# A change to a kernel

A Trainium2 kernel in raw Bass. Each change is traced through the code before it is run; then its result is given, and at the end why.

## The inputs

From the reference program:

~~~python
D_MODEL = 1024
BATCH = 1
SEQ = 512
DEPTH = 1
D_MIX = D_MODEL
ATTN_HEAD_DIM = 64
ATTN_HEADS = (D_MIX // 2) // ATTN_HEAD_DIM
ATTN_KV_HEADS = 2
ATTN_WIDTH = ATTN_HEADS * ATTN_HEAD_DIM
ATTN_KV_WIDTH = ATTN_KV_HEADS * ATTN_HEAD_DIM
WINDOW = 128
BLOCK = 128
ROPE_THETA = 10000.0
GLA_HEADS = 4
GLA_WIDTH = D_MIX - ATTN_WIDTH
GLA_DV = GLA_WIDTH // GLA_HEADS
GLA_DK = GLA_DV // 2
GLA_QK_WIDTH = GLA_HEADS * GLA_DK
GLA_GATE_RANK = 16
GLA_GATE_TAU = 16.0
GLA_CHUNK = 64
D_FF = 2816
PLE_DIM = 256
EPS = 1e-6
IN_SIZES = (ATTN_WIDTH, ATTN_KV_WIDTH, ATTN_KV_WIDTH,
            GLA_QK_WIDTH, GLA_QK_WIDTH, GLA_WIDTH, GLA_GATE_RANK, GLA_WIDTH)
D_IN = sum(IN_SIZES)
DEPTH_2 = 2
MEM_LEN = 256
BLOCK_Q = 128
CONV_W = 3
CONV_CH = D_MODEL // 2
DIFF_HEADS = 4
DIFF_HEAD_DIM = 64
DIFF_V_DIM = 2 * DIFF_HEAD_DIM
DIFF_QK = DIFF_HEADS * 2 * DIFF_HEAD_DIM
DIFF_WIDTH = DIFF_HEADS * DIFF_V_DIM
EVEN_IN = 3 * CONV_CH + 2 * DIFF_QK + DIFF_WIDTH
SB_HEADS = 16
def setup_inputs(seed=0):
    out = dict(first_inputs(seed))
    for name, value in second_inputs(seed + 1).items():
        if name != "x":
            out[name + "_2"] = value
    return out
def setup_inputs(seed=0):
    import zlib
    import numpy as np
    out = dict(_drawn_inputs(seed))
    spreads = {}
    factors = {'q_norm': 8.0,
     'k_norm': 7.386,
     'attn_sinks': 8.0,
     'ple_gate_norm': 4.704,
     'norm_xattn_2': 8.0,
     'norm_mem_2': 8.0,
     'norm_ffn_2': 3.997,
     'even_q_gain_2': 7.149,
     'even_k_gain_2': 7.4,
     'even_subln_2': 6.174,
     'x_q_gain_2': 8.0,
     'x_k_gain_2': 8.0}
    for name, (base, spread) in spreads.items():
        noise = np.random.default_rng([zlib.crc32(name.encode()), seed]).standard_normal(out[name].shape)
        drawn = base * np.exp(spread * noise) if base else spread * noise
        out[name] = __import__('jax').numpy.asarray(drawn.astype(out[name].dtype))
    for name, factor in factors.items():
        out[name] = (out[name] * factor).astype(out[name].dtype)
    return out
~~~

## The kernel

This version passes the check below. Parts that the changes do not touch are left out, as marked.

~~~python
from contextlib import ExitStack
import concourse.bass as bass
import numpy as np
from concourse import mybir
P = 128
SEQ = 512
D = 1024
KT = D // P
DFF = 2816
FT = DFF // P
EPS = 1e-6
NEG = -1e30
TILES = 16
SLAB = TILES * P
NB = SEQ // P
MEM = 256
# ... lines 17 to 21 left out
GROUPS = [8, 8, 6]
DOWN = KT // 2
MLP_SLABS = sum(GROUPS) + DOWN * len(GROUPS)
MIX1_SLABS = 10
MIX1_FIRST = 6
EVEN_SLABS = 12
EVEN_FIRST = 6
# ... lines 29 to 31 left out
AT_MIX1 = AT_MLP1 + MLP_SLABS
AT_MLP2 = AT_MIX1 + MIX1_SLABS + DOWN
AT_PLE = AT_MLP2 + MLP_SLABS
AT_EVEN = AT_PLE + 1 + DOWN
# ... lines 36 to 44 left out
OFF = [0, 4 * P, 7 * P, 9 * P]
# ... lines 46 to 49 left out
CROSS_ITEMS = [(h, half) for h in range(4) for half in range(2)]
STICK_ITEMS = 16 * NB
STICK_DEPTH = 4
SOFTPLUS_LINEAR = 30.0
Z_BANKS = [4, 5, 6, 7, 0, 1]
OP_SLIDE = 2 * KT
# ... lines 56 to 61 stand in the diff
        out[name] = at
# ... lines 63 to 73 left out
    def done(self, sem):
        k = sem.name
        self.n[k] = self.n.get(k, 0) + 1
        self.eng.wait_ge(sem, self.i * self.per.get(k, 0) + self.n[k])
# ... lines 78 to 85 left out
def build(nc, wstream, gains, conv_w, lam_in, base, rope, later, gla_masks, alibi, gate_up,
          x_in, p_in, mem_in, out):
    ctx = ExitStack()
    with ctx:
        def sb(name, shape, dt=FP32, scope=ctx):
            return scope.enter_context(nc.sbuf_tensor(name, shape, dt))
        def sem(name):
            return ctx.enter_context(nc.semaphore(name))
# ... lines 94 to 97 left out
        op_hi = sb("op_hi", [P, KT, SEQ], FP32R)
        op_lo = sb("op_lo", [P, KT, SEQ], FP32R)
# ... lines 100 to 104 left out
        ident, ones, halves = cbase[:, 0, :], cbase[:, 1, :], cbase[:, 2, :]
# ... lines 106 to 112 stand in the diff
        sums = sb("sums", [P, SEQ])
# ... lines 114 to 116 left out
        def gcol(name, k=0, n=1):
            return g_sb[:, GAIN[name] + k:GAIN[name] + k + n]
# ... lines 119 to 135 left out
                m1_q = sb("m1_q", [P, 4, SEQ], FP32, t)
# ... lines 137 to 153 left out
                gl_end = sb("gl_end", [P, 2, NB], FP32, t)
# ... lines 155 to 160 stand in the diff
            ev_k = sb("ev_k", [P, 4, SEQ], FP32, s)
# ... lines 162 to 184 left out
        ps = ctx.enter_context(nc.psum_tensor("ps", [P, 8, SEQ], FP32))
# ... lines 186 to 188 left out
        slab_done = sem("slab_done")
        acc_free = sem("acc_free")
# ... lines 191 to 196 stand in the diff
        scaled_ready = sem("scaled_ready")
# ... lines 198 to 200 left out
        xsq_ready = sem("xsq_ready")
        xsq_used = sem("xsq_used")
        sums_summed = sem("sums_summed")
        rs_x_ready = sem("rs_x_ready")
        tile_ready = sem("tile_ready")
        sq_ready = sem("sq_ready")
        sq_summed = sem("sq_summed")
        rs_ready = sem("rs_ready")
        rs_used = sem("rs_used")
        v_step = sem("v_step")
        a_step = sem("a_step")
        s_ready = sem("s_ready")
        m_ready = sem("m_ready")
        e_ready = sem("e_ready")
# ... lines 215 to 220 left out
        slide_copied = sem("slide_copied")
# ... lines 222 to 239 left out
        emb_done = sem("emb_done")
# ... lines 241 to 257 left out
        aux = {k: sem("landed_" + k) for k in
# ... lines 259 to 264 stand in the diff
            if AT_EVEN + EVEN_FIRST <= c < AT_EVEN + EVEN_SLABS:
                return 2
            return 2 * (c % 2)
        def acc(c, j):
            return ps[:, pair_of(c) + j, :]
        def acc_rows(c):
            b = pair_of(c)
            return ps[:, b:b + 2, :].rearrange("p b (r n) -> p (b r) n", r=2)
# ... lines 273 to 327 left out
        def _(pe):
            n = {"op": 0, "h": 0, "sq": 0, "job": 0, "rot": 0, "it": 0, "xsq": 0, "norm": 0}
            mm_ = nc.tensor.matmul
            def start_slab(c, off=0):
# ... lines 332 to 338 stand in the diff
                        pe.wait_ge(wait[0], wait[1] + (k + 1))
                    for j in range(2):
                        o, w = acc(c, j)[:, 0:cols], slice((j * kt + k) * P, (j * kt + k + 1) * P)
# ... lines 342 to 347 stand in the diff
                wh = w_hi[:, c % 4, :].rearrange("p (k n) -> p k n", k=KT)
                wl = w_lo[:, c % 4, :].rearrange("p (k n) -> p k n", k=KT)
                for r in range(rows // P):
                    o = acc_rows(c)[:, r, :]
                    for k in range(KT):
                        xh, xl = hi[:, k, r * P:(r + 1) * P], lo[:, k, r * P:(r + 1) * P]
                        mm_(o, xh, wh[:, k, :], start=(k == 0), stop=False)
# ... lines 355 to 363 stand in the diff
                        start=(k == 0), stop=(k == tiles - 1)).then_inc(sq_summed, 1)
                    n["sq"] += 1
                n["job"] += 1
            def sum_rows(cols=SEQ, columns=True):
                n["xsq"] += KT
                pe.wait_ge(xsq_used, n["xsq"])
                if n["norm"]:
                    pe.wait_ge(rs_x_ready, n["norm"])
                if n["job"]:
                    pe.wait_ge(rs_ready, n["job"])
                mm = mm_(ps[:, SS, 0:cols], ones, sums[:, 0:cols], start=True, stop=True)
                if columns:
                    for b in range(cols // P):
                        mm = mm_(ps[:, 5, b:b + 1], sums[:, b * P:(b + 1) * P], ones[:, 0:1],
                                 start=True, stop=True)
                mm.then_inc(sums_summed, 1)
                n["norm"] += 1
            def mlp(at):
                def up(c, off=0, wait=None):
                    to_features(c, off, wait=wait)
                def down(c, size, off, h):
                    for d in range(DOWN):
                        to_features(c + d, off, h_hi, h_lo, size, wait=(h_ready, h) if d == 0 else None)
                up(at, wait=(op_ready, n["op"]))
                sum_rows(columns=False)
                with pe.Fori(0, 2) as i:
                    for f in range(1, 8):
                        up(at + f, 12 * i)
                    down(at + 8, 8, 12 * i, 8 * i + n["h"])
                    up(at + 12, 12 * i)
                for f in range(1, GROUPS[2]):
                    up(at + 24 + f)
                down(at + 24 + GROUPS[2], GROUPS[2], 0, n["h"] + 16)
                n["op"] += KT
# ... lines 398 to 428 stand in the diff
                pe.wait_ge(rs_used, n["job"])
                pe.wait_ge(acc_free, slabs + 2)
# ... lines 431 to 477 left out
            to_features(c + 4)
            rotate(m1_k[:], job + 4)
# ... lines 480 to 485 stand in the diff
            n["op"] += KT
            def slide_scores(i, t, b):
                lo = max(b - 1, 0) * P
                w = (b + 1) * P - lo
# ... lines 490 to 500 stand in the diff
                w = 2 if b else 1
                if b == 0 and t >= 1:
                    pe.wait_ge(slide_copied, t)
# ... lines 504 to 511 left out
            pe.wait_ge(ident_ready, 1)
# ... lines 513 to 519 stand in the diff
                    pe.wait_ge(gl_qk_ready, l)
# ... lines 521 to 577 left out
            for o in range(KT):
                if o >= 2:
                    pe.wait_ge(tile_ready, TILES_PLE + o - 1)
                for k in range(2):
                    w = slice((o * 2 + k) * P, (o * 2 + k + 1) * P)
                    mm_(acc(c, o % 2), w_hi[:, c % 4, w], pl_hi[:, k, :], start=(k == 0), stop=False)
# ... lines 584 to 592 stand in the diff
                if d == 0:
                    sum_rows()
# ... lines 595 to 608 left out
            def diff_out(it, h, b):
                if b == 0 and h >= 1:
                    pe.wait_ge(tile_ready, TILES_DIFF + h)
                for a in range(b + 1):
                    mm = mm_(ps[:, 1, b * P:(b + 1) * P], ev_v[:, a, h * P:(h + 1) * P],
# ... lines 614 to 621 stand in the diff
                sum_squares(1)
            project(AT_EVEN + EVEN_SLABS)
            def cross(at, layer):
                keys, values = KEYS(at), 2 - KEYS(at)
                def out_bank(h, d):
                    return values + 1 if d == 0 else (keys + 1 if h < 3 else values)
                def project_keys(h):
# ... lines 629 to 632 left out
                    for k in range(KT):
                        if h == 0:
                            pe.wait_ge(mem_ready, KT * layer + k + 1)
                        for j in range(2):
# ... lines 637 to 640 left out
                                skip_group_check=True)
# ... lines 642 to 653 stand in the diff
                            mm_(o, xh, wh[:, k, :], start=(k == 0), stop=False)
                            mm_(o, xl, wh[:, k, :], start=False, stop=False)
                            mm = mm_(o, xh, wl[:, k, :], start=False, stop=(k == KT - 1))
                    mm.then_inc(slab_done, 1)
                for d in range(4):
# ... lines 659 to 673 stand in the diff
                        h, half = CROSS_ITEMS[i]
                        if half == 0:
                            pe.wait_ge(rs_used, n["job"])
                        if i >= 2:
                            pe.wait_ge(e_ready, i0 + i - 1)
# ... lines 679 to 757 left out
            N = STICK_ITEMS
# ... lines 759 to 767 left out
            mlp(AT_CONV1)
# ... lines 769 to 775 stand in the diff
                    return
                act.wait_ge(w_landed[c % 2], 16 * half + 16 * (c // 2 + 1))
                if c >= 4:
                    act.wait_ge(slab_done, off + (c - 3))
                elif c == 3:
                    act.wait_ge(slab_done, off + 1)
                f_(w_hi[:, c % 4, :], w_raw[:, c % 2, :], ACT.Copy).then_inc(w_hi_ready, 1)
# ... lines 783 to 791 left out
            def square_made(src, slab=None):
                if slab is not None:
                    act.wait_ge(acc_free, slab + 3)
                else:
# ... lines 796 to 809 stand in the diff
                    act.wait_ge(xsq_used, n["xsq"] - 1)
                f_(sq[:, n["xsq"] % 2, 0:src.shape[1]], src, ACT.Square).then_inc(xsq_ready, 1)
                n["xsq"] += 1
            def norm_x(name, at, early, update=None):
                def high_part(k):
                    f_(op_hi[:, k, :], x[:, k, :], ACT.Copy, scale=gcol(name, k)).then_inc(op_hi_ready, 1)
                def updated(k):
                    if at:
                        act.wait_ge(acc_free, at - DOWN + k // 2 + 3)
                    else:
# ... lines 820 to 834 stand in the diff
                for k in range(KT - 2, KT):
                    square_sum(x[:, k, :])
            def inverse_rms_x(row=rs_x, columns=rs_col[:, 0:NB]):
                n["norm"] += 1
                act.wait_ge(sums_summed, n["norm"])
                pairs = [(row[:], ps[:, SS, 0:row.shape[1]])]
                if columns is not None:
                    pairs.append((columns, ps[:, 5, 0:columns.shape[1]]))
                for dst, src in pairs:
                    f_(dst, src, ACT.Ln, bias=gcol("eps"), scale=1.0 / D).then_inc(a_step, 1)
                    done(a_step)
                for dst, _ in pairs:
                    ins = f_(dst, dst, ACT.Exp, scale=-0.5)
                ins.then_inc(rs_x_ready, 1)
# ... lines 849 to 900 left out
            def attention(N, exps, copies, c, between):
                i0 = n["it"]
                for i in range(N + 1):
                    if i < N:
# ... lines 905 to 912 stand in the diff
            act.wait_ge(gains_landed, 16)
            norm_x("ffn1", 0, True)
# ... lines 915 to 948 left out
            f_(sp, sp, ACT.Ln, bias=1.0).then_inc(soft_ready, 1)
            def slide_exps(it, i):
                t, b = SLIDE_ITEMS[i]
# ... lines 952 to 958 stand in the diff
            act.wait_ge(op_ready, OP_SLIDE + 4)
# ... lines 960 to 976 left out
            mlp(AT_MLP2)
# ... lines 978 to 986 stand in the diff
                    f_(pl_g[:, j, :], pl_g[:, j, :], ACT.Sigmoid).then_inc(gated, 1)
            for d in range(DOWN - 1):
# ... lines 989 to 1010 left out
            f_(stat[:, 12:14], stat[:, 12:14], ACT.Exp).then_inc(lam_exps, 1)
            act.wait_ge(bias_ready, 1)
# ... lines 1013 to 1019 stand in the diff
            for d in range(DOWN):
                high(AT_EVEN + EVEN_SLABS + d + 3)
            def cross(at, layer):
# ... lines 1023 to 1026 left out
                act.wait_ge(aux[f"mem{layer}"], 16)
                for k in range(KT):
                    if layer == 0:
# ... lines 1030 to 1042 stand in the diff
                        square_made(cr_k[:, 2 * h + k, :], at + 4 + 2 * h)
# ... lines 1044 to 1080 left out
            N = STICK_ITEMS
# ... lines 1082 to 1111 left out
        def _(dve):
# ... lines 1113 to 1119 stand in the diff
                done(v_step)
                v.tensor_tensor(lo, src, hi.bitcast(FP32), ALU.subtract).then_inc(signal, 1)
                done(signal)
            def operand(k, src):
                cut(src, op_hi[:, k, :], op_lo[:, k, :], op_ready)
# ... lines 1125 to 1131 stand in the diff
                    n["job"] += 1
                else:
                    ins.then_inc(v_step, 1)
                    done(v_step)
            def low_part(name, k):
                n["x_op"] += 1
                n["op"] += 1
                dve.wait_ge(op_hi_ready, n["x_op"])
                v.scalar_tensor_tensor(op_lo[:, k, :], x[:, k, :], gcol(name, k), op_hi[:, k, :].bitcast(FP32),
                                       ALU.mult, ALU.subtract).then_inc(op_ready, 1)
                done(op_ready)
            def add_squares(k, cols=SEQ):
                src = sq[:, n["xsq"] % 2, 0:cols]
# ... lines 1145 to 1161 stand in the diff
            def use_rs_x():
                n["norm"] += 1
                dve.wait_ge(rs_x_ready, n["norm"])
            def rs_rows(rows, n_cols, c0=0):
                return rs_col[:, c0:c0 + rows].unsqueeze(2).to_broadcast([P, rows, n_cols])
            def head_norm(tiles, gains_, cols=SEQ):
                for i, (tile, g) in enumerate(zip(tiles, gains_)):
                    apply(tile, tile, g, cols, last=(i == len(tiles) - 1))
            def onto_x(c, d, off=0, half=1.0):
                dve.wait_ge(slab_done, off + (c + 1))
                for j in range(2):
                    ins = v.scalar_tensor_tensor(x[:, 2 * d + j, :], acc(c, j), half, x[:, 2 * d + j, :],
                                                 ALU.mult, ALU.add)
                    if j:
                        ins.then_inc(acc_free, 1)
                        done(acc_free)
                    else:
                        ins.then_inc(v_step, 1)
                        done(v_step)
            def keep(c, dsts, scale=None):
                dve.wait_ge(slab_done, c + 1)
                for j, dst in enumerate(dsts):
# ... lines 1184 to 1186 left out
                    else:
                        ins = v.scalar_tensor_tensor(dst, acc(c, j), scale, rs_x[:], ALU.mult, ALU.mult)
# ... lines 1189 to 1191 left out
                    else:
                        ins.then_inc(v_step, 1)
                        done(v_step)
            def keep_rows(c, dst, cols=256):
# ... lines 1196 to 1210 stand in the diff
                        v.tensor_tensor(u_buf[:, 0, :], acc(c, 0), rs_x[:], ALU.mult).then_inc(scaled_ready, 1)
                        done(scaled_ready)
                        v.tensor_tensor(u_buf[:, 1, :], acc(c, 1), rs_x[:], ALU.mult).then_inc(acc_free, 1)
# ... lines 1214 to 1253 left out
                for f in range(1, GROUPS[2]):
# ... lines 1255 to 1261 stand in the diff
                mx, negm = stat[:, st:st + 2], stat[:, st + 2:st + 4]
# ... lines 1263 to 1270 left out
            def probabilities(it, s, width, sinks=False, lam=None):
# ... lines 1272 to 1285 left out
                else:
                    v.tensor_scalar(r[:, 1:2], r[:, 1:2], lam, None, ALU.mult).then_inc(v_step, 1)
                    done(v_step)
                    v.tensor_scalar(a, a, r[:, 0:1], None, ALU.mult).then_inc(v_step, 1)
# ... lines 1290 to 1296 stand in the diff
                        maxs(i0 + i, i)
                    if 1 <= i <= N:
# ... lines 1299 to 1313 stand in the diff
            cos, sin = m1_c[:, 0:SEQ], m1_c[:, SEQ:2 * SEQ]
# ... lines 1315 to 1366 left out
            def slide_between(k):
                if k < 2:
                    keep(c + 6 + k, [m1_gog[:, 2 * k, :], m1_gog[:, 2 * k + 1, :]])
                elif k == 2:
# ... lines 1371 to 1389 stand in the diff
                                       gl_e[:], ALU.mult)
            def gl_decays(l):
                half, size = 1 << (l - 1), 1 << l
# ... lines 1393 to 1405 left out
            def gl_masked(l):
                for bp in range(2):
                    dve.wait_ge(gl_p_ready, 2 * l + bp + 1)
                    if l >= 1:
                        dve.wait_ge(gl_pv_done, 2 * (l - 1) + bp + 1)
                    raw = ps[:, 4 + 2 * bp:6 + 2 * bp, :].rearrange("p c (a n) -> p (c a) n", n=P)
                    v.tensor_tensor(gl_a[:, bp, :, :], raw, spread(gl_mask[:, l, :], 8),
                                    ALU.mult).then_inc(gl_a_ready, 1)
                    done(gl_a_ready)
# ... lines 1415 to 1418 left out
            dve.wait_ge(gl_p_ready, 2 * (LEVELS + 1))
            blocks = b_flat.rearrange("p (a n) -> p a n", n=P)
# ... lines 1421 to 1426 stand in the diff
            v.tensor_tensor(gl_e[:].rearrange("p (a n) -> p a n", n=P), ends.to_broadcast([P, 2 * NB, P]),
                            blocks, ALU.subtract).then_inc(gl_e_ready, 1)
            done(gl_e_ready)
            dve.wait_ge(gl_x_ready, LEVELS + 2)
            gl_mul(gl_k, m1_gk).then_inc(gl_qk_ready, 1)
# ... lines 1432 to 1438 stand in the diff
            done(gl_s_ready)
            for b in range(2, NB):
                dve.wait_ge(gl_s_ready, b - 1)
                for t in range(2):
                    ins = v.scalar_tensor_tensor(gl_state[:, b, t, :], gl_state[:, b - 1, t, :],
# ... lines 1444 to 1459 left out
            for h in range(4):
# ... lines 1461 to 1464 left out
                operand(4 + h, tmp[:])
            update_and_norm(AT_MIX1 + MIX1_SLABS, "ffn2")
# ... lines 1467 to 1482 stand in the diff
                dve.wait_ge(slab_done, c + 1)
                for j in range(2):
                    v.tensor_tensor(pl_g[:, j, :], acc(c, j), rs_x[:], ALU.mult).then_inc(gate_scaled, 1)
# ... lines 1486 to 1491 stand in the diff
                    ins = v.tensor_tensor(x[:, k, :], x[:, k, :], tmp[:], ALU.add)
                    if j:
                        ins.then_inc(acc_free, 1)
# ... lines 1495 to 1558 left out
            v.tensor_scalar(stat[:, 15:16], gcol("subln"), 1.0 - LAM0, None, ALU.mult).then_inc(v_step, 1)
            done(v_step)
# ... lines 1561 to 1571 stand in the diff
                    dve.wait_ge(pv_ready, it + 1)
                    v.tensor_copy(ev_q[:, h, :], ps[:, 1, :]).then_inc(tile_ready, 1)
                    done(tile_ready)
# ... lines 1575 to 1581 stand in the diff
                operand(4 + h, tmp[:])
            update_and_norm(AT_EVEN + EVEN_SLABS, "x0")
            def cross(at, layer):
# ... lines 1585 to 1606 left out
                def norm_keys(h):
                    head_norm([cr_k[:, 2 * h + k, :] for k in range(2)], [gcol(f"xk{layer}", k) for k in range(2)],
                              MEM)
# ... lines 1610 to 1615 left out
                if layer == 0:
# ... lines 1617 to 1624 stand in the diff
                    if i < N:
# ... lines 1626 to 1662 left out
            N = STICK_ITEMS
# ... lines 1664 to 1703 left out
    kt = w.shape[0] // P
# ... lines 1705 to 1730 left out
    for size in GROUPS:
# ... lines 1732 to 1754 left out
        size, half = 1 << l, 1 << (l - 1)
# ... lines 1756 to 1769 left out
    slabs = _mlp(i["ffn1_w_gate"][0], i["ffn1_w_up"][0], i["ffn1_w_down"][0])
# ... lines 1771 to 1798 left out
    cols = {
        "ffn1": bp(i["ffn1_norm"][0]), "mix": bp(i["mix_norm"][0]), "ffn2": bp(i["ffn2_norm"][0]),
        "ple_gate": bp(i["ple_gate_norm"][0]), "ple": bp(i["ple_norm"][0]),
        "q": bp(twice(i["q_norm"][0])), "k": bp(twice(i["k_norm"][0])), "gate_b": bp(i["gla_b_gate"][0]),
        "gla_out": bp(i["gla_out_norm"][0]), "eq": bp(twice(i["even_q_gain_2"][0])),
        "ek": bp(twice(i["even_k_gain_2"][0])), "subln": bp(i["even_subln_2"][0]),
# ... lines 1805 to 1841 left out
~~~

## The check

Each version is built for the chip and then run in the instruction-level simulator with its race detector on. The run must end, and the outputs must be finite and agree with the reference within bounds. A version can fail by a data race, a semaphore race, a deadlock, NaN or inf, wrong values, a read of memory that it has not written, or a refusal by the build. The simulator fills memory that was never written with NaN and refuses most reads of bytes that still belong to an earlier tile. The race detector takes semaphore waits and drains, with what follows from them, as order. Queue order serves between TensorE's matmuls and transposes, except in the row-tile case below; on another engine it does not order a compute instruction's write after an earlier compute instruction's read, whatever the distance. It also counts as data races, when nothing orders them, two engines on one PSUM bank and 32-partition quadrant, reads included; two matmuls from different row tiles of one tiling mode into one bank and quadrant; and two Pool instructions in which different Q7 cores both read or both write the same 16 partitions, the cores being counted from each operand's start partition. A wait on an engine's compute instruction covers its earlier compute instructions. Most reads of SBUF or PSUM bytes last written under another tensor's name are refused, padding included.

## Change 1, to the kernel above

~~~diff
--- before.py
+++ after.py
@@ -56,6 +56,13 @@
 TILES_PLE = 4
 TILES_DIFF = TILES_PLE + KT - 1
 LEVELS = 7
+def spread_quarters(slabs, steps):
+    at = {}
+    for q in range(4 * slabs):
+        at.setdefault(q * steps // (4 * slabs), []).append(q)
+    return at, {i: q // 4 for i, qs in at.items() for q in qs if q % 4 == 3}
+SLIDE_QUARTERS, SLIDE_ENDS = spread_quarters(MIX1_SLABS - MIX1_FIRST, 14)
+DIFF_QUARTERS, DIFF_ENDS = spread_quarters(EVEN_SLABS - EVEN_FIRST, 14)
 def column_map(sizes):
     at, out = 0, {}
     for name, n in sizes:
@@ -106,7 +113,7 @@
         g_sb = sb("g_sb", [P, GAINS])
         stat = sb("stat", [P, 32])
         sq = sb("sq", [P, 2, SEQ])
-        rs = sb("rs", [P, SEQ])
+        rs = sb("rs", [P, 2, SEQ])
         rs_x = sb("rs_x", [P, SEQ])
         rs_mem = sb("rs_mem", [P, MEM])
         rs_col = sb("rs_col", [P, 8])
@@ -155,6 +162,7 @@
         with ExitStack() as s:
             pl_e = sb("pl_e", [P, KT, SEQ], FP32, s)
             pl_g = sb("pl_g", [P, 2, SEQ], FP32, s)
+            rs_emb = sb("rs_emb", [P, SEQ], FP32, s)
         with ExitStack() as s:
             ev_y = sb("ev_y", [P, 4, SEQ], FP32, s)
             ev_q = sb("ev_q", [P, 4, SEQ], FP32, s)
@@ -191,6 +199,7 @@
         x_landed = [sem(f"x_landed{q}") for q in range(4)]
         base_landed = sem("base_landed")
         gains_landed = sem("gains_landed")
+        op_used = sem("op_used")
         op_hi_ready = sem("op_hi_ready")
         op_ready = sem("op_ready")
         h_ready = sem("h_ready")
@@ -259,6 +268,7 @@
                ["m1_c", "gup", "gl_mask", "p", "bias", "lam", "mem0", "mem1", "taps0", "taps1", "od_mask"]}
         out_written = sem("out_written")
         SS = 4
+        JOB_BANKS = [4, 7]
         def pair_of(c):
             if AT_MIX1 + MIX1_FIRST <= c < AT_MIX1 + MIX1_SLABS:
                 return 0
@@ -332,7 +342,7 @@
                 pe.wait_ge(w_ready, off + (c + 1))
                 same = pair_of(c) == pair_of(c - 1)
                 pe.wait_ge(acc_free, off + (c + (2 if same else 1)))
-            def to_features(c, off=0, hi=op_hi, lo=op_lo, kt=KT, cols=SEQ, wait=None):
+            def to_features(c, off=0, hi=op_hi, lo=op_lo, kt=KT, cols=SEQ, wait=None, last=False):
                 start_slab(c, off)
                 for k in range(kt):
                     if wait is not None:
@@ -342,6 +352,8 @@
                         mm_(o, w_hi[:, c % 4, w], hi[:, k, 0:cols], start=(k == 0), stop=False)
                         mm_(o, w_hi[:, c % 4, w], lo[:, k, 0:cols], start=False, stop=False)
                         mm = mm_(o, w_lo[:, c % 4, w], hi[:, k, 0:cols], start=False, stop=(k == kt - 1))
+                    if last and k < kt - 1:
+                        mm.then_inc(op_used, 1)
                 mm.then_inc(slab_done, 1)
             def to_positions(c, hi=op_hi, lo=op_lo, rows=SEQ):
                 start_slab(c)
@@ -355,9 +367,10 @@
                         mm_(o, xl, wh[:, k, :], start=False, stop=False)
                         mm = mm_(o, xh, wl[:, k, :], start=False, stop=(k == KT - 1))
                 mm.then_inc(slab_done, 1)
-            def sum_squares(tiles, mat=ones, cols=SEQ, bank=SS):
-                if n["job"] >= 1:
-                    pe.wait_ge(rs_ready, n["job"])
+            def sum_squares(tiles, mat=ones, cols=SEQ, bank=None):
+                if n["job"] >= 2:
+                    pe.wait_ge(rs_ready, n["job"] - 1)
+                bank = JOB_BANKS[n["job"] % 2] if bank is None else bank
                 for k in range(tiles):
                     pe.wait_ge(sq_ready, n["sq"] + 1)
                     mm_(ps[:, bank, 0:cols], mat, sq[:, n["sq"] % 2, 0:cols],
@@ -398,31 +411,31 @@
                 n["h"] += FT
             def project(at):
                 for d in range(DOWN):
-                    to_features(at + d, wait=(op_ready, n["op"]) if d == 0 else None)
+                    to_features(at + d, wait=(op_ready, n["op"]) if d == 0 else None, last=(d == DOWN - 1))
                 n["op"] += KT
-            def half_features(c, j):
-                if j == 0:
+            def quarter_features(c, q):
+                if q == 0:
                     start_slab(c)
-                for k in range(KT):
+                j = q // 2
+                for k in range(KT // 2 * (q % 2), KT // 2 * (q % 2 + 1)):
                     w = slice((j * KT + k) * P, (j * KT + k + 1) * P)
                     mm_(acc(c, j), w_hi[:, c % 4, w], op_hi[:, k, :], start=(k == 0), stop=False)
                     mm_(acc(c, j), w_hi[:, c % 4, w], op_lo[:, k, :], start=False, stop=False)
                     mm = mm_(acc(c, j), w_lo[:, c % 4, w], op_hi[:, k, :], start=False, stop=(k == KT - 1))
-                if j:
+                if q == 3:
                     mm.then_inc(slab_done, 1)
-            def half_positions(c, half):
-                if half == 0:
+            def quarter_positions(c, r):
+                if r == 0:
                     start_slab(c)
                 wh = w_hi[:, c % 4, :].rearrange("p (k n) -> p k n", k=KT)
                 wl = w_lo[:, c % 4, :].rearrange("p (k n) -> p k n", k=KT)
-                for r in (2 * half, 2 * half + 1):
-                    o = acc_rows(c)[:, r, :]
-                    for k in range(KT):
-                        xh, xl = op_hi[:, k, r * P:(r + 1) * P], op_lo[:, k, r * P:(r + 1) * P]
-                        mm_(o, xh, wh[:, k, :], start=(k == 0), stop=False)
-                        mm_(o, xl, wh[:, k, :], start=False, stop=False)
-                        mm = mm_(o, xh, wl[:, k, :], start=False, stop=(k == KT - 1))
-                if half:
+                o = acc_rows(c)[:, r, :]
+                for k in range(KT):
+                    xh, xl = op_hi[:, k, r * P:(r + 1) * P], op_lo[:, k, r * P:(r + 1) * P]
+                    mm_(o, xh, wh[:, k, :], start=(k == 0), stop=False)
+                    mm_(o, xl, wh[:, k, :], start=False, stop=False)
+                    mm = mm_(o, xh, wl[:, k, :], start=False, stop=(k == KT - 1))
+                if r == 3:
                     mm.then_inc(slab_done, 1)
             def attention(slabs, items, score_parts, p_blocks, outputs, turn_banks, between):
                 i0, N, T = n["it"], len(items), len(turn_banks)
@@ -480,6 +493,8 @@
             pe.wait_ge(aux["gup"], 16)
             pe.wait_ge(acc_free, c + 2 + 3)
             for t in range(2):
+                if t:
+                    pe.wait_ge(rs_ready, n["job"])
                 mm = mm_(ps[:, 6 + t, :], m1_gup[:, t, :], m1_glr[:], start=True, stop=True)
             mm.then_inc(gate_ready, 1)
             to_features(c + 5)
@@ -490,11 +505,8 @@
                 return [(ps[:, 4 + 2 * (i % 2) + j, 0:w], m1_q[64 * j:64 * j + 64, t, b * P:(b + 1) * P],
                          m1_k[64 * j:64 * j + 64, lo:(b + 1) * P], m1_band[:, 2 * P - w:2 * P]) for j in range(2)]
             def slide_between(i):
-                k = i // 2
-                if k < 2:
-                    half_features(AT_MIX1 + MIX1_FIRST + k, i % 2)
-                elif k < MIX1_SLABS - MIX1_FIRST:
-                    half_positions(AT_MIX1 + MIX1_FIRST + k, i % 2)
+                for q in SLIDE_QUARTERS.get(i, []):
+                    (quarter_features if q < 8 else quarter_positions)(AT_MIX1 + MIX1_FIRST + q // 4, q % 4)
             def slide_blocks(it, t, b):
                 return [m1_s[:, it % 2, j, a * P:(a + 1) * P] for j in range(2) for a in range(2 if b else 1)]
             def slide_out(it, t, b):
@@ -513,7 +525,8 @@
             pe.wait_ge(band_ready, 1)
             attention(AT_MIX1 + MIX1_FIRST, SLIDE_ITEMS, slide_scores, slide_blocks, slide_out, [2],
                       slide_between)
-            pe.wait_ge(op_ready, n["op"] + 4)
+            pe.wait_ge(slide_copied, 4)
+            pe.wait_ge(e_ready, n["it"])
             def gl_products(l):
                 q, k = (m1_gq, m1_gk) if l == 0 else (gl_q, gl_k)
                 if l > 0:
@@ -584,9 +597,12 @@
                     mm_(acc(c, o % 2), w_hi[:, c % 4, w], pl_lo[:, k, :], start=False, stop=False)
                     mm = mm_(acc(c, o % 2), w_lo[:, c % 4, w], pl_hi[:, k, :], start=False, stop=(k == 1))
                 mm.then_inc(emb_done if o < KT - 1 else slab_done, 1)
-            sum_squares(KT)
             sum_rows(columns=False)
-            project(AT_PLE + 1)
+            to_features(AT_PLE + 1, wait=(op_ready, n["op"]))
+            sum_rows(columns=False)
+            for d in range(1, DOWN):
+                to_features(AT_PLE + 1 + d, last=(d == DOWN - 1))
+            n["op"] += KT
             c = AT_EVEN
             for d in range(4):
                 to_features(c + d, wait=(op_ready, n["op"]) if d == 0 else None)
@@ -614,8 +630,8 @@
                              ev_pt[:, it % 2, a * P:(a + 1) * P], start=(a == 0), stop=(a == b))
                 mm.then_inc(pv_ready, 1)
             def diff_between(i):
-                if i < 2 * (EVEN_SLABS - EVEN_FIRST):
-                    half_features(AT_EVEN + EVEN_FIRST + i // 2, i % 2)
+                for q in DIFF_QUARTERS.get(i, []):
+                    quarter_features(AT_EVEN + EVEN_FIRST + q // 4, q % 4)
             pe.wait_ge(bias_ready, 1)
             attention(AT_EVEN + EVEN_FIRST, DIFF_ITEMS, diff_scores, diff_blocks, diff_out, [0], diff_between)
             for h in range(4):
@@ -642,12 +658,14 @@
                             mm = mm_(o, w_lo[:, c % 4, w], cr_mhi[:, k, :], start=False, stop=(k == KT - 1),
                                      skip_group_check=True)
                     mm.then_inc(slab_done, 1)
-                def project_values(h):
+                def project_values(h, meanwhile=None):
                     c = at + 5 + 2 * h
                     start_slab(c)
                     wh = w_hi[:, c % 4, :].rearrange("p (k n) -> p k n", k=KT)
                     wl = w_lo[:, c % 4, :].rearrange("p (k n) -> p k n", k=KT)
                     for r in range(2):
+                        if r and meanwhile is not None:
+                            meanwhile()
                         o = ps[:, values, r * 256:(r + 1) * 256]
                         for k in range(KT):
                             xh, xl = cr_mhi[:, k, r * P:(r + 1) * P], cr_mlo[:, k, r * P:(r + 1) * P]
@@ -659,15 +677,14 @@
                     to_features(at + d, wait=(op_ready, n["op"]) if d == 0 else None)
                     if d == 0:
                         sum_rows(columns=False)
-                        if layer == 0:
-                            sum_rows(MEM)
-                    if d >= 1:
+                    else:
                         sum_squares(2)
+                    if d == 2 and layer == 0:
+                        sum_rows(MEM)
                 n["op"] += KT
                 project_keys(0)
                 sum_squares(2)
-                project_values(0)
-                sum_squares(2, ones, MEM, keys)
+                project_values(0, lambda: sum_squares(2, ones, MEM, keys))
                 i0, N = n["it"], len(CROSS_ITEMS)
                 for i in range(N + 2):
                     if i < N:
@@ -769,7 +786,8 @@
         @block.scalar
         def _(act):
             done = Signals(act).done
-            n = {"sq": 0, "job": 0, "tile": 0, "it": 0, "h": 0, "conv": 0, "summed": 0, "xsq": 0, "norm": 0}
+            n = {"sq": 0, "job": 0, "tile": 0, "it": 0, "h": 0, "conv": 0, "summed": 0, "xsq": 0, "norm": 0,
+                 "used": 0}
             f_ = nc.scalar.activation
             def high(c, off=0, half=0):
                 if c >= SLABS:
@@ -796,14 +814,16 @@
                     n["tile"] += 1
                     act.wait_ge(tile_ready, n["tile"])
                 square(src)
-            def inverse_rms(size, cols=SEQ, tiles=1, bank=SS):
+            def inverse_rms(size, cols=SEQ, tiles=1, bank=None):
                 n["summed"] += tiles
                 act.wait_ge(sq_summed, n["summed"])
-                if n["job"] >= 1:
-                    act.wait_ge(rs_used, n["job"])
-                f_(rs[:, 0:cols], ps[:, bank, 0:cols], ACT.Ln, bias=gcol("eps"), scale=1.0 / size).then_inc(a_step, 1)
+                if n["job"] >= 2:
+                    act.wait_ge(rs_used, n["job"] - 1)
+                bank = JOB_BANKS[n["job"] % 2] if bank is None else bank
+                o = rs[:, n["job"] % 2, 0:cols]
+                f_(o, ps[:, bank, 0:cols], ACT.Ln, bias=gcol("eps"), scale=1.0 / size).then_inc(a_step, 1)
                 done(a_step)
-                f_(rs[:, 0:cols], rs[:, 0:cols], ACT.Exp, scale=-0.5).then_inc(rs_ready, 1)
+                f_(o, o, ACT.Exp, scale=-0.5).then_inc(rs_ready, 1)
                 n["job"] += 1
             def square_sum(src):
                 if n["xsq"] >= 2:
@@ -820,15 +840,15 @@
                         act.wait_ge(x_landed[k // 2], 16)
                 for k in range(KT - 2):
                     updated(k)
-                    if early:
-                        high_part(k)
+                    if not early:
+                        n["used"] += 1
+                        act.wait_ge(op_used, n["used"])
+                    high_part(k)
                     square_sum(x[:, k, :])
+                if not early:
+                    n["used"] += 1
                 if update is not None:
                     update()
-                if not early:
-                    act.wait_ge(slab_done, at)
-                    for k in range(KT - 2):
-                        high_part(k)
                 for k in range(KT - 2, KT):
                     updated(k)
                     high_part(k)
@@ -905,8 +925,8 @@
                         exps(i0 + i, i)
                     if i >= 1:
                         copies(i0 + i - 1, i - 1)
-                    if i % 2 and i < 2 * between:
-                        high(c + i // 2 + 3)
+                    if i in between:
+                        high(c + between[i] + 3)
                 n["it"] += N
             logs_and_exps()
             high(0)
@@ -952,7 +972,7 @@
                 exponentials(it, m1_s, 2 * P if b else P, sinks=2 * t)
             attention(len(SLIDE_ITEMS), slide_exps,
                       lambda it, i: copy_turned(it, m1_pt, 4 * P if SLIDE_ITEMS[i][1] else 2 * P, [2]),
-                      c + MIX1_FIRST, MIX1_SLABS - MIX1_FIRST)
+                      c + MIX1_FIRST, SLIDE_ENDS)
             act.wait_ge(acc_free, AT_MIX1 + 7 + 3)
             f_(m1_gog[:], m1_gog[:], ACT.Silu).then_inc(silu_ready, 1)
             logs_and_exps()
@@ -978,9 +998,15 @@
             norm_x("ple_gate", AT_PLE, True)
             high(AT_PLE + 3)
             for k in range(KT):
-                square_made(pl_e[:, k, :], AT_PLE if k == KT - 1 else None)
-            inverse_rms(D, tiles=KT)
-            inverse_rms_x(columns=None)
+                if k < KT - 1:
+                    n["tile"] += 1
+                    act.wait_ge(tile_ready, n["tile"])
+                else:
+                    act.wait_ge(acc_free, AT_PLE + 3)
+                square_sum(pl_e[:, k, :])
+                if k == 1:
+                    inverse_rms_x(columns=None)
+            inverse_rms_x(rs_emb, None)
             def gate(d):
                 for j in range(2):
                     act.wait_ge(gate_scaled, 2 * d + j + 1)
@@ -1013,7 +1039,7 @@
             attention(len(DIFF_ITEMS),
                       lambda it, i: exponentials(it, ev_s, (DIFF_ITEMS[i][1] + 1) * P),
                       lambda it, i: copy_turned(it, ev_pt, (DIFF_ITEMS[i][1] + 1) * P, [0]),
-                      c + EVEN_FIRST, EVEN_SLABS - EVEN_FIRST)
+                      c + EVEN_FIRST, DIFF_ENDS)
             for h in range(4):
                 square_made(ev_q[:, h, :])
                 inverse_rms(P)
@@ -1030,13 +1056,13 @@
                         square_sum(cr_m[:, k, :])
                     f_(cr_mhi[:, k, :], cr_m[:, k, :], ACT.Copy, scale=gcol(f"mem{layer}", k)
                        ).then_inc(mem_hi_ready, 1)
-                if layer == 0:
-                    inverse_rms_x(rs_mem, rs_col[:, NB:NB + 2])
                 high(at + 4)
                 for h in range(4):
                     for k in range(2):
                         square_made(cr_q[:, 2 * h + k, :], at + h)
                     inverse_rms(2 * P, tiles=2)
+                    if h == 1 and layer == 0:
+                        inverse_rms_x(rs_mem, rs_col[:, NB:NB + 2])
                     high(at + h + 2 + 3)
                 def square_keys(h):
                     for k in range(2):
@@ -1113,7 +1139,7 @@
             mine = Signals(dve)
             done = mine.done
             n = {"op": 0, "job": 0, "it": 0, "rot": 0, "h": 0, "taps": 0, "tile": 0, "xsq": 0,
-                 "x_op": 0, "norm": 0}
+                 "x_op": 0, "norm": 0, "sums": 0}
             v = nc.vector
             def cut(src, hi, lo, signal):
                 v.tensor_copy(hi, src).then_inc(v_step, 1)
@@ -1125,7 +1151,7 @@
                 n["op"] += 1
             def apply(dst, src, gain, cols=SEQ, last=True):
                 dve.wait_ge(rs_ready, n["job"] + 1)
-                ins = v.scalar_tensor_tensor(dst, src, gain, rs[:, 0:cols], ALU.mult, ALU.mult)
+                ins = v.scalar_tensor_tensor(dst, src, gain, rs[:, n["job"] % 2, 0:cols], ALU.mult, ALU.mult)
                 if last:
                     ins.then_inc(rs_used, 1)
                     done(rs_used)
@@ -1145,17 +1171,19 @@
                 n["xsq"] += 1
                 dve.wait_ge(xsq_ready, n["xsq"])
                 if k == 0:
+                    if n["sums"]:
+                        dve.wait_ge(sums_summed, n["sums"])
+                    n["sums"] += 1
                     v.tensor_copy(sums[:, 0:cols], src).then_inc(xsq_used, 1)
                 else:
                     v.tensor_tensor(sums[:, 0:cols], sums[:, 0:cols], src, ALU.add).then_inc(xsq_used, 1)
                 done(xsq_used)
-            def norm_x(name, update, early=False):
+            def norm_x(name, update):
                 for k in range(KT - 2):
-                    if early:
-                        low_part(name, k)
+                    low_part(name, k)
                     add_squares(k)
                 update()
-                for k in range(0 if not early else KT - 2, KT):
+                for k in range(KT - 2, KT):
                     low_part(name, k)
                 for k in range(KT - 2, KT):
                     add_squares(k)
@@ -1196,15 +1224,18 @@
                 dve.wait_ge(slab_done, c + 1)
                 v.tensor_tensor(dst, acc_rows(c)[:, :, 0:cols], rs_rows(NB, cols), ALU.mult).then_inc(acc_free, 1)
                 done(acc_free)
-            def update_and_norm(c, name, scale=1.0, early=False):
+            def update_and_norm(c, name, scale=1.0, also=None):
                 for d in range(DOWN - 1):
                     onto_x(c + d, d, 0, scale)
-                last = lambda: onto_x(c + DOWN - 1, DOWN - 1, 0, scale)
+                def last():
+                    onto_x(c + DOWN - 1, DOWN - 1, 0, scale)
+                    if also is not None:
+                        also()
                 if name is None:
                     last()
                 else:
-                    norm_x(name, last, early)
-            def mlp(at, name, conv=False, scale=0.5):
+                    norm_x(name, last)
+            def mlp(at, name, conv=False, scale=0.5, also=None):
                 def up(c, f, i):
                     dve.wait_ge(slab_done, 12 * i + (c + 1))
                     if conv:
@@ -1255,7 +1286,7 @@
                     up(at + 24 + f, 16 + f, 0)
                 n["h"] += FT
                 n["taps"] += 2 * FT if conv else 0
-                update_and_norm(at + 24 + GROUPS[2], name, scale, early=True)
+                update_and_norm(at + 24 + GROUPS[2], name, scale, also)
             def maxima(it, width, sinks=None):
                 dve.wait_ge(s_ready, it + 1)
                 st = 16 * (it % 2)
@@ -1290,7 +1321,7 @@
                     done(v_step)
                     v.scalar_tensor_tensor(a, b, r[:, 1:2], a, ALU.mult, ALU.add).then_inc(p_ready, 1)
                     done(p_ready)
-            def attention(N, maxs, probs, outs, between):
+            def attention(N, maxs, probs, outs, between, ends):
                 i0 = n["it"]
                 for i in range(N + 3):
                     if i < N:
@@ -1299,15 +1330,15 @@
                         probs(i0 + i - 1, i - 1)
                     if i >= 3:
                         outs(i0 + i - 3, i - 3)
-                    if i % 2:
-                        between(i // 2)
+                    if i in ends:
+                        between(ends[i])
                 n["it"] += N
             v.memset(stat[:, 30:31], 0.0).then_inc(acc_free, 1)
             done(acc_free)
             v.memset(stat[:, 31:32], 0.0).then_inc(acc_free, 1)
             done(acc_free)
             dve.wait_ge(gains_landed, 16)
-            norm_x("ffn1", lambda: None, True)
+            norm_x("ffn1", lambda: None)
             mlp(AT_MLP1, "mix")
             use_rs_x()
             c = AT_MIX1
@@ -1371,19 +1402,18 @@
                     keep_rows(c + 8, m1_gv[:, :, P:3 * P])
                 elif k == 3:
                     keep_rows(c + 9, m1_gv[:, :, 3 * P:4 * P], cols=P)
-                    operand(0, m1_q[:, 0, :])
             def slide_out(it, i):
                 t, b = SLIDE_ITEMS[i]
                 if b == NB - 1:
                     dve.wait_ge(pv_ready, it + 1)
                     v.tensor_copy(m1_q[:, t, :], ps[:, 3, :]).then_inc(slide_copied, 1)
                     done(slide_copied)
-                    if t:
-                        operand(t, m1_q[:, t, :])
             attention(len(SLIDE_ITEMS),
                       lambda it, i: maxima(it, 2 * P if SLIDE_ITEMS[i][1] else P, 2 * SLIDE_ITEMS[i][0]),
                       lambda it, i: probabilities(it, m1_s, 2 * P if SLIDE_ITEMS[i][1] else P, sinks=True),
-                      slide_out, slide_between)
+                      slide_out, slide_between, SLIDE_ENDS)
+            for t in range(4):
+                operand(t, m1_q[:, t, :])
             b_flat = m1_b[:].rearrange("p a n -> p (a n)")
             def gl_mul(dst, src):
                 return v.tensor_tensor(dst[:].rearrange("p a n -> p (a n)"), src[:].rearrange("p a n -> p (a n)"),
@@ -1421,6 +1451,7 @@
             ends = blocks[:, :, P - 1:P]
             v.tensor_copy(gl_e[:], b_flat).then_inc(gl_e_ready, 1)
             done(gl_e_ready)
+            gl_masked(LEVELS)
             dve.wait_ge(gl_x_ready, LEVELS + 1)
             gl_mul(gl_q, m1_gq).then_inc(v_step, 1)
             done(v_step)
@@ -1432,7 +1463,6 @@
             done(gl_qk_ready)
             v.tensor_copy(gl_end[:].rearrange("p a b -> p (a b)").unsqueeze(2), ends).then_inc(gl_e_ready, 1)
             done(gl_e_ready)
-            gl_masked(LEVELS)
             dve.wait_ge(gl_x_ready, LEVELS + 3)
             dve.wait_ge(gl_u_ready, 1)
             v.tensor_copy(gl_state[:, 1, :, :], ps[:, 6:8, 0:P]).then_inc(gl_s_ready, 1)
@@ -1467,16 +1497,20 @@
             dve.wait_ge(aux["p"], 16)
             for k in range(2):
                 cut(pl_p[:, k, :], pl_hi[:, k, :], pl_lo[:, k, :], p_cut)
-            mlp(AT_MLP2, "ple_gate")
-            for o in range(KT):
-                if o < KT - 1:
-                    dve.wait_ge(emb_done, o + 1)
-                else:
-                    dve.wait_ge(slab_done, AT_PLE + 1)
-                v.tensor_copy(pl_e[:, o, :], acc(AT_PLE, o % 2)).then_inc(
-                    tile_ready if o < KT - 1 else acc_free, 1)
-                done(tile_ready if o < KT - 1 else acc_free)
-            head_norm([pl_e[:, k, :] for k in range(KT)], [gcol("ple", k) for k in range(KT)])
+            def keep_embedding(first, end):
+                for o in range(first, end):
+                    if o < KT - 1:
+                        dve.wait_ge(emb_done, o + 1)
+                    else:
+                        dve.wait_ge(slab_done, AT_PLE + 1)
+                    v.tensor_copy(pl_e[:, o, :], acc(AT_PLE, o % 2)).then_inc(
+                        tile_ready if o < KT - 1 else acc_free, 1)
+                    done(tile_ready if o < KT - 1 else acc_free)
+            mlp(AT_MLP2, "ple_gate", also=lambda: keep_embedding(0, 3))
+            keep_embedding(3, KT)
+            for k in range(KT):
+                add_squares(k)
+            use_rs_x()
             use_rs_x()
             def gate(d):
                 c = AT_PLE + 1 + d
@@ -1486,6 +1520,9 @@
                     done(gate_scaled)
                 for j in range(2):
                     k = 2 * d + j
+                    v.scalar_tensor_tensor(pl_e[:, k, :], pl_e[:, k, :], gcol("ple", k), rs_emb[:], ALU.mult,
+                                           ALU.mult).then_inc(v_step, 1)
+                    done(v_step)
                     dve.wait_ge(gated, k + 1)
                     v.tensor_tensor(tmp[:], pl_g[:, j, :], pl_e[:, k, :], ALU.mult).then_inc(v_step, 1)
                     done(v_step)
@@ -1561,11 +1598,8 @@
             def diff_between(k):
                 if k < 4:
                     convolve(k)
-                elif k < 6:
+                else:
                     out_gate(k - 4)
-                elif k < 8:
-                    for t in range(2 * (k - 6), 2 * (k - 6) + 2):
-                        operand(t, ev_y[:, t, :])
             def diff_out(it, i):
                 h, b = DIFF_ITEMS[i]
                 if b == NB - 1:
@@ -1575,7 +1609,9 @@
             attention(len(DIFF_ITEMS),
                       lambda it, i: maxima(it, (DIFF_ITEMS[i][1] + 1) * P),
                       lambda it, i: probabilities(it, ev_s, (DIFF_ITEMS[i][1] + 1) * P, lam=neg_lam),
-                      diff_out, diff_between)
+                      diff_out, diff_between, DIFF_ENDS)
+            for t in range(4):
+                operand(t, ev_y[:, t, :])
             dve.wait_ge(tile_ready, TILES_DIFF + 4)
             for h in range(4):
                 apply(tmp[:], ev_q[:, h, :], stat[:, 15:16])
@@ -1617,8 +1653,8 @@
                     use_rs_x()
                 keep_keys(0)
                 norm_queries(3)
+                norm_keys(0)
                 keep_values(0)
-                norm_keys(0)
                 i0, N = n["it"], len(CROSS_ITEMS)
                 for i in range(N + 3):
                     it = i0 + i
~~~

### Trace

1. Hunks in order.
- Two quarter tables replace half-slab pacing. `rs` becomes two slots, `rs_emb` is added in the pl scope, and semaphore `op_used` is new.
- `JOB_BANKS = [4, 7]`, `last=` in `to_features`, and `sum_squares`/`inverse_rms` run two jobs deep.
- PE gets quarter functions, a wait before gate matmul t=1 (bank 7), other waits before `gl_products`, embedding norm by `sum_rows`, and reordered cross sums.
- ACT `norm_x` waits on `op_used` per tile, highs follow `*_ENDS`, and the PLE squares go to `square_sum`.
- DVE `add_squares` waits on `sums_summed`, `norm_x` interleaves, `keep_embedding` moves into mlp, slide/diff operands move after attention, `gl_masked(LEVELS)` moves up, and `norm_keys(0)` precedes `keep_values(0)`.

2. Two job slots. Job j writes `rs[:, j%2]` after `rs_used >= j-1`, so jobs 0..j-2 have been applied. Jobs 0 and 1 need no wait, and job 2 waits for 1. PE waits `rs_ready >= j-1`, so ACT has read job j-2's bank. The key jobs name their bank but still count on all three engines. The PLE job goes from all three counters at once, so parity agrees.

3. Do `sum_rows` (banks 4, 5) and the jobs collide? `sum_rows` waits `rs_ready` for all jobs. A following `sum_squares` waits `sq_ready`, which ACT raises only after its earlier `inverse_rms_x` reads in the printed orders. In cross layer 0 PE runs slab, sum x0, slab, job h0, slab, job h1, sum MEM, slab, job h2. ACT runs h0, h1, `inverse_rms_x(rs_mem, ...)`, h2: same order.

4. Bank 7 against others. Gate t=1 waits `rs_ready, n["job"]`, every job so far. Attention scores on banks 4..7 wait `rs_used, n["job"]`. After diff attention the jobs wait on `square_made(ev_q...)`, behind all the ACT exps; each exp follows its DVE maximum. The banks of `rotate` and of the GLA output are in left-out lines.

5. `op_used`. The last project slab raises it at k=0..6: 7 increments. ACT consumes six, adds one: 7 per norm. The second norm's first wait is 8, the second project's k=0. Tiles 6 and 7 wait `acc_free` of the last slab, which follows `slab_done`. The increment sits on the last j=1 matmul for that k, and PE matmuls complete in program order, so j=0 and the `op_lo` reads are covered. DVE `low_part` waits `op_hi_ready` and inherits that.

6. Can ACT now block the slab it waits for? The last slab needs its high part and earlier accumulators. In even, the ends issue highs for slabs 9..14; the loop's d=0 issues 15, the last project slab, before the norm. DVE has done three updates before `low_part`, so the slab's `acc_free` is met. In PLE the matching highs are left out. Only `gate(3)`-type work after the last slab belongs in `update()` by the printed shape.

7. Slide quarters: `q*14//16` gives q0,q1 at 0, q2 at 1, q3 at 2, q4 at 3, q7 at 6, q8 at 7, q11 at 9, q12 at 10, q15 at 13. Ends are {2:0, 6:1, 9:2, 13:3}. Slab 1 starts at PE step 3 and needs DVE step 2, which needs PE step 2's `slab_done`: no cycle. ACT's highs at 2, 6, 9, 13 are slabs 9..12; slab 9 is first used at step 10.

8. Diff quarters: `q*14//24` gives ends {1:0, 4:1, 6:2, 8:3, 11:4, 13:5}. Slab 2 starts with q8, also at step 4, just after q7. Does PE wait inside one step for DVE's step 4? DVE needs maxima(4), probs(3) and between(1). Probs(3) needs ACT exps(3), which follows copies(1) of ACT step 2, a turn of an earlier PE step. Outs(1) does nothing since b is not NB-1. At step 11 (q19, q20) outs(8) likewise does nothing. If scores precede `between` in the left-out PE loop, as the lag of the other loops fits, this moves on. Slab 11's high comes at ACT step 6.

9. Operands moved. DVE writes `op_hi[0..3]` after `keep_rows(c + 9...)`, which waits the last quarter's `slab_done`; in diff `out_gate(1)` frees the last slab. The old PE wait `op_ready +4` covered keeps and score reads. Now `slide_copied >= 4` comes from DVE step 18, after step 13's keep, and `e_ready, n["it"]` covers ACT's score reads in 4..7. The turned bank 2 was copied before the last output matmul. ACT keeps its `op_ready, OP_SLIDE + 4` wait (16+4).

10. `gl_masked(7)` moved up: `gl_p_ready` 16 was already waited just above. It needs `gl_pv_done` 14, whose matmuls depend on masks of level 6, already issued. It touches neither `gl_e`, `gl_q` nor `gl_k`. The PE order around the last values is left out.

11. PLE. DVE does the last update, copies 0..2, low parts and squares 6, 7, then copies 3..7. PE o=2 waits for the first copy; none of the copies needs `rs_x`. ACT in the norm needs `xsq_used` 5 and 6 above the norm's start, already given. ACT then squares tiles 0 and 1, takes the gate norm, then tile 2 waits for DVE's add of tile 0, which waits `sums_summed` of that gate norm. PE issues that sum after o=7, needing only DVE copies: no cycle. The second sum waits `rs_x_ready`, so bank 4 has been read. `rs_emb` is written by ACT; DVE's two `use_rs_x` calls precede `gate`. Scale 1/D equals the old `inverse_rms(D)`.

12. `sums`: tile 0 waits `sums_summed` at the count of earlier sums, and PE raises one per `sum_rows`, on the last matmul. For MEM the wait is for x0's sum, issued right after slab `at`. `sq` slots: ACT no longer waits the MEM sum before squaring `cr_q`. Could DVE still be reading slots with MEM squares 6 and 7? `square_made(cr_q, at)` waits `acc_free` from DVE's keep; if DVE adds the MEM squares before that keep, this closes, but those lines are left out.

13. Cross keys: PE's key sum sits between the two value halves. ACT's squares wait `acc_free` at + 4 from `keep_keys(0)`, and DVE's `norm_keys(0)` precedes `keep_values(0)`. Nothing in that chain needs `keep_values(0)`. Bank `keys` was read by `keep_keys` first; the halves in `values` are separate closed groups.

14. Space: 2 KiB more always, 2 KiB more in the pl scope only; the total cannot be formed. New operands are fp32 SBUF or single-PSUM-input reads, legal on ACT and DVE.

15. Weighing: no printed line shows a fault. The riskiest new access is ACT's early write of `op_hi[k]` while the last project slab runs, closed by `act.wait_ge(op_used, n["used"])`. The residual risk is unseen order around the MEM squares, `rotate` banks and space. A pass is expected.

Verdict before the run: it passes the check (chance of passing: 77 in 100).

### Result

The version passed the check.

## Why change 1 passed

A near version failed with a data race:

~~~text
RaceCondition: Single-core race (core 0)
WRITE(sums) without proper synchronization with prior op READ(sums) which is PE instruction #4518, but this WRITE is only synchronized with PE instructions through #4517.
Prior Instruction I-4140 :  PE Matmult wait:S[rs_ready]>=9 out=[dt.float32@ps_set+2048:[[4096, 128], [1, 512]]] in=[dt.float32@sums_set:[[512, 128], [1, 512]], dt.float32@cbase_set+128:[[384, 128], [1, 128]]] start_tensor_calc=True stop_tensor_calc=True tile_size=(128, 128) tile_position=(0, 0)  update:S[sums_summed]++1
[cut]
~~~

From that version to this one:

~~~diff
--- before.py
+++ after.py
@@ -1140,5 +1140,5 @@
             done = mine.done
             n = {"op": 0, "job": 0, "it": 0, "rot": 0, "h": 0, "taps": 0, "tile": 0, "xsq": 0,
-                 "x_op": 0, "norm": 0}
+                 "x_op": 0, "norm": 0, "sums": 0}
             v = nc.vector
             def cut(src, hi, lo, signal):
@@ -1172,4 +1172,7 @@
                 dve.wait_ge(xsq_ready, n["xsq"])
                 if k == 0:
+                    if n["sums"]:
+                        dve.wait_ge(sums_summed, n["sums"])
+                    n["sums"] += 1
                     v.tensor_copy(sums[:, 0:cols], src).then_inc(xsq_used, 1)
                 else:
~~~

The weakest place is the reuse of `sums` in the PLE stage. The gate norm's sum is read by `mm_(ps[:, SS, 0:cols], ones, sums[:, 0:cols], ...)`, and DVE then overwrites `sums` for the embedding, in `add_squares(0)`, before its first `use_rs_x()`. ACT squares embedding tiles 0 and 1 before `inverse_rms_x(columns=None)`, so `xsq_ready` says nothing about PE's read.

What holds is `dve.wait_ge(sums_summed, n["sums"])`. The matmul that reads `sums` last raises `sums_summed`, and PE matmuls complete in program order.

The near version lacks exactly that wait and its counter. Its message names a WRITE(sums) against a PE Matmult reading `sums` into offset 2048, which is bank 4, ordered only through #4517 while the reader is #4518. DVE's last PE wait there is `slab_done, AT_PLE + 1`, on the matmul just before `sum_rows`, so this is likely the PLE pair; the part of the message printed here names neither the line nor the writing engine, but the lines that differ guard only DVE's first copy into `sums`.

Before the change the embedding squares went through `sum_squares(KT)` and never touched `sums`. The deciding rule, from the check, is that a write needs a wait or a drain, or what follows from them, that covers another engine's earlier read. The wait makes no cycle, because the DVE work that this PE sum needs, copies and adds of squares, is all issued earlier.

The trace in hindsight. Steps 11 and 12 decided it: they found the wait on `sums_summed` before tile 0's overwrite and showed that PE can issue that sum without DVE's later work. Step 11's "needing only DVE copies" says too little: `sum_rows` also waits `xsq_used` for DVE's adds of the gate norm's squares, which DVE issues before that overwrite too.

Among the steps that rested on left-out lines are 4 (the banks of `rotate` and the GLA output), 6 (the PLE highs and the order inside `update()`), 8 (scores before `between`, the item list), 10 (PE order around the last values), 12 (where DVE adds the MEM squares) and 14 (the space total). The pass settles these for the build and the simulated run only; behaviour on a chip was not run.

To carry over. When a shared sum buffer takes on a second use, check that its first overwrite waits on the matmul that read the previous contents, and that this matmul does not itself need the overwriting engine's later work.
